# A change to a kernel

A Trainium2 kernel in Tile. Each change is traced through the code before it is run; then its result is given, and at the end why.

## The inputs

From the reference program:

~~~python
D_MODEL = 1024
BATCH = 1
SEQ = 512
DEPTH = 2
DEC_BATCH = 8
DEC_SEQ = 8
PAST_LEN = 4096
PAGE_SIZE = 128
N_A_LAYERS = DEPTH // 2
N_B_LAYERS = DEPTH - N_A_LAYERS
D_RNN = D_MODEL
N_RNN_BLOCKS = 8
RNN_BLOCK = D_RNN // N_RNN_BLOCKS
CONV_WIDTH = 4
RG_C = 8.0
HEAD_DIM = 64
N_HEADS = D_MODEL // HEAD_DIM
N_KV_HEADS = 4
GROUP = N_HEADS // N_KV_HEADS
WINDOW = 128
ROT_DIM = HEAD_DIM // 4
ROPE_THETA = 500000.0
D_FF = ((8 * D_MODEL + 3 * 256 - 1) // (3 * 256)) * 256
EPS = 1e-6
NEG_INF = -1e30
kernel_name = 'yoco_rglru_swa_sink_adaln_step'
_drawn_inputs = setup_inputs
def setup_inputs(seed: int = 0) -> dict:
    key = jax.random.key(seed)
    ks = iter(jax.random.split(key, 32))
    f32 = jnp.float32
    D = D_MODEL
    def nrm(shape, scale):
        return jax.random.normal(next(ks), shape, f32) * scale
    u = jax.random.uniform(next(ks), (N_A_LAYERS, D_RNN), f32, 0.9, 0.999)
    a0 = u ** (1.0 / RG_C)
    rnn_lambda = jnp.log(a0) - jnp.log1p(-a0)
    return {
        'x_prompt': nrm((BATCH, SEQ, D), 1.0),
        'x_sample': nrm((DEC_BATCH, DEC_SEQ, D), 1.0),
        'c_prompt': nrm((BATCH, D), 1.0),
        'c_sample': nrm((DEC_BATCH, D), 1.0),
        'state_conv': nrm((N_A_LAYERS, DEC_BATCH, CONV_WIDTH - 1, D_RNN), 1.0),
        'state_h': nrm((N_A_LAYERS, DEC_BATCH, D_RNN), 0.5),
        'cache_k': nrm((DEC_BATCH, WINDOW, N_KV_HEADS, HEAD_DIM), 1.0),
        'cache_v': nrm((DEC_BATCH, WINDOW, N_KV_HEADS, HEAD_DIM), 1.0),
        'ada_w': nrm((DEPTH, D, 6 * D), 0.5 * D ** -0.5),
        'ada_b': nrm((DEPTH, 6 * D), 0.05),
        'norm_g': 1.0 + nrm((DEPTH, 2, D), 0.02),
        'rnn_w_in': nrm((N_A_LAYERS, D, 2 * D_RNN), D ** -0.5),
        'rnn_conv_w': nrm((N_A_LAYERS, CONV_WIDTH, D_RNN), CONV_WIDTH ** -0.5),
        'rnn_conv_b': nrm((N_A_LAYERS, D_RNN), 0.02),
        'rnn_gate_w': nrm((N_A_LAYERS, N_RNN_BLOCKS, RNN_BLOCK, 2 * RNN_BLOCK), RNN_BLOCK ** -0.5),
        'rnn_gate_b': nrm((N_A_LAYERS, N_RNN_BLOCKS, 2 * RNN_BLOCK), 0.1),
        'rnn_lambda': rnn_lambda,
        'rnn_w_out': nrm((N_A_LAYERS, D_RNN, D), D_RNN ** -0.5),
        'kv_ada_w': nrm((D, 2 * D), 0.5 * D ** -0.5),
        'kv_ada_b': nrm((2 * D,), 0.05),
        'kv_norm_g': 1.0 + nrm((D,), 0.02),
        'w_kv': nrm((D, 2 * N_KV_HEADS * HEAD_DIM), D ** -0.5),
        'attn_w_q': nrm((N_B_LAYERS, D, N_HEADS * HEAD_DIM), D ** -0.5),
        'attn_sinks': nrm((N_B_LAYERS, N_HEADS), 1.0),
        'attn_w_o': nrm((N_B_LAYERS, N_HEADS * HEAD_DIM, D), (N_HEADS * HEAD_DIM) ** -0.5),
        'ffn_w_in': nrm((DEPTH, D, 2 * D_FF), D ** -0.5),
        'ffn_w_out': nrm((DEPTH, D_FF, D), D_FF ** -0.5),
        'final_g': 1.0 + nrm((D,), 0.02),
    }
def setup_inputs(seed=0):
    import zlib
    import numpy as np
    out = dict(_drawn_inputs(seed))
    spreads = {}
    factors = {'norm_g': 2.831, 'kv_norm_g': 8.84, 'attn_sinks': 8.0, 'final_g': 9.779}
    for name, (base, spread) in spreads.items():
        noise = np.random.default_rng([zlib.crc32(name.encode()), seed]).standard_normal(out[name].shape)
        drawn = base * np.exp(spread * noise) if base else spread * noise
        out[name] = __import__('jax').numpy.asarray(drawn.astype(out[name].dtype))
    for name, factor in factors.items():
        out[name] = (out[name] * factor).astype(out[name].dtype)
    return out
~~~

## The kernel

This version passes the check below. Parts that the changes do not touch are left out, as marked.

~~~python
import math
from collections import deque
from contextlib import ExitStack
import numpy as np
import concourse.bass as bass
import concourse.tile as tile
from concourse import mybir
from concourse.masks import make_identity
from concourse._compat import with_exitstack
F32 = mybir.dt.float32
F32R = mybir.dt.float32r
BF16 = mybir.dt.bfloat16
AF = mybir.ActivationFunctionType
ALU = mybir.AluOpType
AX = mybir.AxisListType
P = 128
D = 1024
KC = D // P
DFF = 2816
NF = DFF // P
NB = 8
NT = 8
HP = 256
HC = 288
CW = 300
XW = 303
EPS = 1e-6
# ... lines 28 to 33 stand in the diff
KVSH, KVSC = 6, 7
L1 = 8
TABLES = [("exp", {"Exp", "Tanh"}), ("sigmoid", {"Sigmoid", "Tanh"}), ("sqrt", {"Sqrt"}),
          ("gelu", {"Gelu_apprx_tanh", "Tanh"}), ("silu", {"Silu", "Tanh"})]
FREE_FUNCS = {"Identity", "Copy", "Square"}
def _free(ap):
    n = 1
    for _, c in ap.ap[1:]:
# ... lines 42 to 67 left out
        for name, args, kw in self.chain:
# ... lines 69 to 72 left out
class Recorder:
    def __init__(self, shadow):
        self.shadow = shadow
        self.ops = []
# ... lines 77 to 79 left out
        self.order = {}
        self.bias = 0
# ... lines 82 to 93 left out
        hi = o
        for st, c in ap.ap[1:]:
            hi += abs(st) * (c - 1)
        return ap.tensor.name, p0, p0 + ap.ap[0][1], o * size, (hi + 1) * size
    def add(self, eng, emit, cost, outs, ins, func=None, lat=0):
        op = Op()
        op.i = len(self.ops)
        op.prio = op.i + self.bias
        op.eng, op.emit, op.cost, op.func, op.lat = eng, emit, cost, func, lat
        op.preds, op.succ, op.allocs, op.tiles = set(), [], [], set()
        for ap, wr in [(x, False) for x in ins] + [(x, True) for x in outs]:
            if str(ap.space).endswith(bass.MemoryType.DRAM):
                continue
            n, p0, p1, lo, hi = self.region(ap)
            if _is_psum(ap):
                p0, p1, lo, hi = 0, P, 0, 2048
            op.tiles.add(n)
            h = self.hist.setdefault(n, [])
            if n in self.kind_of and n not in op.allocs:
                op.allocs.append(n)
            keep = []
            for e in h:
                q, ewr, a0, a1, b0, b1 = e
                if (wr or ewr) and q is not op and a0 < p1 and p0 < a1 and b0 < hi and lo < b1:
                    op.preds.add(q)
                    if wr and p0 <= a0 and a1 <= p1 and lo <= b0 and b1 <= hi:
                        continue
                keep.append(e)
            keep.append((op, wr, p0, p1, lo, hi))
            self.hist[n] = keep
        self.ops.append(op)
        return op
    def schedule(self):
        import bisect
        last = {}
# ... lines 129 to 153 left out
        def alloc_time(op, now):
            t = 0.0
            for n in op.allocs:
# ... lines 157 to 159 left out
                sl = slots[k]
# ... lines 161 to 165 left out
                if o[nxt[k]] != n:
                    if len(sl) <= self.kinds[k][1]:
                        return None
                    u = sorted(sl)[self.kinds[k][1]]
                else:
                    u = min(sl)
                t = max(t, u)
            return t
        def lat(p, op):
            if p.eng == op.eng:
# ... lines 176 to 201 stand in the diff
            if best is None:
                raise RuntimeError("no instruction can go: " + str({e: [(o.i, o.allocs) for _, _, o in avail[e][:3]] for e in engs}) + str({k: len(v) for k, v in slots.items()}))
            _, s, op, sw = best
# ... lines 205 to 211 stand in the diff
                    continue
                k = self.kind_of[n]
                c = [u for u in slots[k] if u <= s] or slots[k]
                slots[k].remove(max(c) if c is not slots[k] else min(c))
                got.add(n)
            op.start = s
            if op.lat:
                free[e] = s + op.cost
# ... lines 220 to 224 left out
            for n in op.tiles:
                if n in last:
                    last[n] -= 1
                    rel_at[n] = max(rel_at[n], op.end)
                    if last[n] == 0:
                        slots[self.kind_of[n]].append(rel_at[n] + 100)
            for q in op.succ:
                q.npred -= 1
                q.ready = max(q.ready, op.end + lat(op, q))
# ... lines 234 to 239 stand in the diff
SAME = {"PE": 0.0, "DVE": 60.0, "ACT": 60.0, "POOL": 60.0, "SP": 0.0}
CROSS = {"PE": 200.0, "DVE": 150.0, "ACT": 150.0, "POOL": 150.0, "SP": 0.0}
class Engine:
    def __init__(self, rec, eng, obj):
        self.rec, self.eng, self.obj = rec, eng, obj
    def __getattr__(self, name):
        def call(*args, **kw):
            self.record(name, args, kw)
        return call
    def record(self, name, args, kw):
        eng, obj = self.eng, self.obj
        outs, ins, vals = [], [], list(args) + list(kw.values())
        isap = lambda v: hasattr(v, "ap") and hasattr(v, "tensor")
        first = kw["out"] if "out" in kw else args[0]
        outs.append(first)
        if isap(kw.get("accum_out")):
            outs.append(kw["accum_out"])
        ins = [v for v in vals if isap(v) and not any(v is o for o in outs)]
        f = max([_free(x) for x in outs + ins])
        scal = len([x for x in ins if _free(x) == 1 and len(x.ap) <= 2 and f > 1])
        ps_ = any(_is_psum(x) for x in ins)
        func, lat = None, 0
        if name == "matmul":
            if kw.get("start") is not True:
# ... lines 264 to 270 stand in the diff
            src = args[1]
            n = max(_free(first) * first.ap[0][1], _free(src) * src.ap[0][1])
            cost, lat = (460.0 if eng == "SP" else 1020.0), n * 4 / 360.0 + 5
        elif eng == "ACT":
            cost = (52 if ps_ else 94) + 0.8333 * f + (0, 90, 187)[min(scal, 2)]
            func = str(args[2]).split(".")[-1] if name == "activation" else "Copy"
        elif eng == "DVE":
            if name == "reciprocal":
                cost = 62 + 6.28 * f
            elif name == "memset":
                cost = 20 + 0.5 * f
            else:
# ... lines 283 to 289 stand in the diff
                cost = 260 + 3.33 * f if scal else 95 + 1.05 * f
            else:
                cost = 120 + 3.3 * min(f, 32) + max(f - 32, 0) * 1.1
        self.rec.add(eng, lambda: getattr(obj, name)(*map(real, args), **{k: real(v) for k, v in kw.items()}), cost, outs, ins, func, lat)
class Slots:
    def __init__(self, rec, pool, kind, w, bufs, dt=F32, reserve=2):
        self.rec, self.pool, self.kind, self.w, self.bufs, self.dt, self.reserve = rec, pool, kind, w, bufs, dt, reserve
# ... lines 297 to 306 left out
    def done(self):
        self.kind.live -= 1
@with_exitstack
def trunk_kernel(ctx, tc, a):
    nc = tc.nc
    rec = Recorder(a["shadow"])
    V, S, G, T, Q = (Engine(rec, n, o) for n, o in (("DVE", nc.vector), ("ACT", nc.scalar), ("POOL", nc.gpsimd), ("PE", nc.tensor), ("SP", nc.sync)))
    cp = ctx.enter_context(tc.tile_pool(name="cp", bufs=1))
    pmm = ctx.enter_context(tc.tile_pool(name="pmm", bufs=7, space=bass.MemoryType.PSUM))
    pada = ctx.enter_context(tc.tile_pool(name="pada", bufs=1, space=bass.MemoryType.PSUM))
    def const(shape, name, dt=F32):
        return cp.tile(shape, dt, tag=name, name=name)
    cnt = [0]
    def ps(pool=pmm, tag="mm"):
        cnt[0] += 1
        return rec.tile(pool, tag, 7 if tag == "mm" else 1, 3 if tag == "mm" else 0, [P, 512], F32, f"{tag}{cnt[0]}")
    def aux():
        return ps()
    x = [const([P, KC, HC], f"x{h}") for h in range(2)]
    hkind = [Slots(rec, cp, f"h{h}", KC * 2 * HC, 1) for h in range(2)]
    raws = Slots(rec, cp, "raw", D, NRAW)
    whs = Slots(rec, cp, "wh", D, 2 * NHI, F32R)
    regs = Slots(rec, cp, "reg", 5120, 1)
    sl = Slots(rec, cp, "sl", SLOT, NSL)
    ta = Slots(rec, cp, "ta", SLOT, NTA)
    tb = Slots(rec, cp, "tb", SLOT, NTB)
# ... lines 333 to 342 stand in the diff
    shT = const([P, NB, KC], "shT")
    xtail = const([P, KC, 3], "xtail")
    cvo = const([P, 2, 4, 3, KC], "cvo")
# ... lines 346 to 359 stand in the diff
    c9 = raws()
    cst = [c9.f[0:9, 0:512], c9.f[0:9, 512:1024]]
    for q in range(2):
        Q.dma_start(cst[q][0:1, :], a["c_prompt"][:, q * 512 : q * 512 + 512])
        Q.dma_start(cst[q][1:9, :], a["c_sample"][:, q * 512 : q * 512 + 512])
    vb = [sl() for _ in range(6)]
# ... lines 366 to 379 left out
    adar = regs()
    xt = [adar.f[:, t * D : (t + 1) * D] for t in range(5)]
    for t in (0, 1, 4, 2, 3):
        if t < 4:
            Q.dma_start(xt[t], a["x_prompt"][0, t * P : (t + 1) * P, :])
        else:
            Q.dma_start(xt[t][0:64, :], a["x_sample"].rearrange("b t d -> (b t) d"))
    for q in range(2):
        S.activation(cst[q], cst[q], AF.Silu)
# ... lines 389 to 405 stand in the diff
    cbT = vecT[:, 72:80]
    gbT = vecT[:, 80:96].rearrange("p (n t) -> p n t", t=2)
    lamT = vecT[:, 96:104]
    for t in (0, 1, 4, 2, 3):
        if t < 4:
            for q in range(2):
                pt = aux()
# ... lines 413 to 415 left out
                dst = x[t // 2][:, 4 * q : 4 * q + 4, (t % 2) * P : (t % 2) * P + P]
                src = pt.rearrange("p (k n) -> p k n", k=4)
# ... lines 418 to 421 left out
        else:
            pt = aux()
            for c in range(KC):
                T.transpose(pt[:, c * 64 : (c + 1) * 64], xt[t][0:64, c * P : (c + 1) * P], ident[0:64, 0:64])
            src = pt.rearrange("p (c n) -> p c n", c=KC)
            for h in range(2):
                V.tensor_copy(x[h][:, :, HP:HC], src[:, :, 32 * h : 32 * h + 32])
    def vectors():
        pt = aux()
        T.transpose(pt[:, 0:96], v1[0:96, :], ident[0:96, 0:96])
        T.transpose(pt[:, 128:160], v6[0:32, :], ident[0:32, 0:32])
        V.tensor_copy(abT[:, 0:96], pt[:, 0:96])
        V.tensor_copy(vecT[:, 0:32], pt[:, 128:160])
    def vectors_rest():
        pt = aux()
# ... lines 437 to 439 left out
        pt = aux()
# ... lines 441 to 450 left out
    def decay_rates():
        tw = sl()
        z, neg, msk, scl, p_, w_, w2, s_ = [tw.f[:, 8 * i : 8 * i + 8] for i in range(8)]
        V.tensor_scalar(hgb[:], vecT[:, 80:96], 0.5, None, ALU.mult)
        V.tensor_scalar(neg, lamT, -1.0, None, ALU.mult)
        V.tensor_tensor(z, lamT, neg, ALU.max)
        V.tensor_scalar(z, z, 87.0, None, ALU.min)
        V.memset(scl, 1.0)
        for kk in (64, 32, 16, 8, 4, 2, 1):
            V.tensor_scalar(msk, z, kk * math.log(2.0), None, ALU.is_ge)
            V.scalar_tensor_tensor(z, msk, -kk * math.log(2.0), z, ALU.mult, ALU.add)
# ... lines 462 to 569 stand in the diff
        return mods[:, g, c, 1 + 4 * h : 5 + 4 * h].unsqueeze(2).to_broadcast([P, 4, NT])
    def v48(t):
        return t.rearrange("p (b t) -> p b t", b=4)
    def square(h, c):
        if c == 0:
            S.activation(acc[h][:], x[h][:, c, :], AF.Square)
        else:
            s = ta()
# ... lines 578 to 626 stand in the diff
    class Unit:
        def __init__(self, kc, srcs):
            self.kc, self.srcs, self.raw, self.hi, self.lo = kc, srcs, None, None, None
            self.left = 2
    units = []
# ... lines 632 to 645 left out
        u.hi, u.lo = whs(), whs()
# ... lines 647 to 658 left out
    def unit_cols(w, c0, k0=0, kc=KC):
        src = w[k0 * P : (k0 + kc) * P, c0 : c0 + P].rearrange("(k p) n -> p k n", p=P)
        u = Unit(kc, [(ALL, slice(0, kc), ALL, src)])
        units.append(u)
        return u
    def product(o, u, ops, first=True, last=True):
        n = u.kc
        hi, lo = u.hi.r, u.lo.r
        for k in range(n):
            xh, xl = ops[k]
            ks = slice(k * P, (k + 1) * P)
# ... lines 670 to 672 left out
    class Job:
        def __init__(self, cost, run, need=(), drops=(), after=None):
            self.cost, self.run, self.need, self.drops, self.after = cost, run, need, drops, after
    jobs = []
    def linear(u, ops, evac, after=None):
        def run(h):
            o = ps()
            product(o[:, 0:HC], u, ops(h))
            evac(h, o)
        jobs.append(Job(0.369 * u.kc, run, (u,), (u,), after))
    def residual(h, o, c, g, last):
        xp, xs = x[h][:, c, 0:HP], v48(x[h][:, c, HP:HC])
        V.scalar_tensor_tensor(xp, o[:, 0:HP], mp(g, c), xp, ALU.mult, ALU.add)
        t = ta()
        V.tensor_tensor(v48(t.f[:, 0:32]), v48(o[:, HP:HC]), msam(g, c, h), ALU.mult)
        G.tensor_tensor(xs, xs, v48(t.f[:, 0:32]), ALU.add)
        t.done()
        if last:
            square(h, c)
    RN = [[None] * KC, [None] * KC]
# ... lines 693 to 701 stand in the diff
                G.tensor_copy(b[:, 0:3], xtail[:, c, :])
            S.copy(b[:, 3 : 3 + HP], o[:, 0:HP])
            sam = b[:, 259:303].rearrange("p (b t) -> p b t", t=11)
            S.copy(sam[:, :, 3:11], v48(o[:, HP:HC]))
            G.tensor_copy(sam[:, :, 0:3], scv[:, h, :, :, c])
            if h == 0:
                G.tensor_copy(xtail[:, c, :], b[:, 256:259])
            else:
                G.tensor_copy(pco[:, :, c], b[:, 256:259])
            G.tensor_copy(cvo[:, h, :, :, c], sam[:, :, 8:11])
            y = s1.f[:, 0:CW]
# ... lines 713 to 774 stand in the diff
                G.tensor_copy(hA[:, c : c + 1], s0.f[:, 255:256])
            else:
                G.tensor_copy(ho[:, 64 + c : 65 + c], s0.f[:, 255:256])
            G.tensor_copy(
# ... lines 779 to 786 stand in the diff
        T.transpose(t[0:96, 0:P], cvo[:, 0].rearrange("p b w c -> p (b w c)"), ident[:])
        T.transpose(t[0:96, P : 2 * P], cvo[:, 1].rearrange("p b w c -> p (b w c)"), ident[:])
        T.transpose(t[0:24, 2 * P : 3 * P], pco.rearrange("p w c -> p (w c)"), ident[:])
        T.transpose(t[0:72, 3 * P : 4 * P], ho[:], ident[:])
        V.tensor_copy(s.f[0:96, 0:256], t[0:96, 0:256])
        V.tensor_copy(s.f[0:24, 256:384], t[0:24, 256:384])
        V.tensor_copy(s.f[0:72, 384:512], t[0:72, 384:512])
        for h in range(2):
            G.dma_start(a["sample_conv"][0, 4 * h : 4 * h + 4].rearrange("b w (r p) -> (b w r) p", p=P), s.f[0:96, h * P : (h + 1) * P])
        G.dma_start(a["prompt_conv"][0, 0].rearrange("w (r p) -> (w r) p", p=P), s.f[0:24, 256:384])
# ... lines 797 to 807 stand in the diff
            V.tensor_tensor(v[:, 0:HP], v[:, 0:HP], s0.f[:, 0:HP], ALU.mult)
            V.tensor_tensor(v48(v[:, HP:HC]), v48(v[:, HP:HC]),
                            s0.f[:, 259:303].rearrange("p (b t) -> p b t", t=11)[:, :, 0:8], ALU.mult)
            RN[h][c] = sl(F32R), sl(F32R)
            split(RN[h][c][0].r[:, 0:HC], RN[h][c][1].r[:, 0:HC], v)
# ... lines 813 to 820 stand in the diff
            modulated_h(h, gsc, gsh)
        return f
    def rnn_done(h):
# ... lines 824 to 829 stand in the diff
            unit_cols(a["rnn_w_out"][0], m * P),
            lambda h: [(s0.r[:, 0:HC], s1.r[:, 0:HC]) for s0, s1 in RN[h]],
            lambda h, o, m=m: residual(h, o, m, G1, True),
            rnn_done if m == KC - 1 else None,
        )
    def ffn(l, g, after):
# ... lines 836 to 841 left out
        def evac_up(f):
            def run(h, o):
# ... lines 844 to 854 left out
        def outs(f0, n, last):
            def ops(h):
# ... lines 857 to 1019 left out
    def new_stat():
        nstat[0] += 1
        return stat[nstat[0] % 4]
# ... lines 1023 to 1086 left out
    OS = [None, None]
# ... lines 1088 to 1092 left out
    def attn_sample(bl):
        def run(h):
# ... lines 1095 to 1124 left out
            def second():
# ... lines 1126 to 1139 left out
                for j in range(2):
                    r = slice(64 * j, 64 * j + 64)
                    dst = OS[h].f[r, 0:256].rearrange("p (g l b t) -> p g l b t", g=2, l=4, b=4)[:, :, :, bl, :]
                    src = av[r, 0:P].rearrange("p (g j l t) -> p g j l t", g=2, j=2, l=4)[:, :, j]
# ... lines 1144 to 1148 left out
    def attn_fin(h):
        flush(0)
        src = OS[h].f[:, 0:256].rearrange("p (c n) -> p c n", c=KC)
# ... lines 1152 to 1155 left out
        def __init__(self, cost, fa, fb, after=None):
# ... lines 1157 to 1172 left out
        linear(u, hops, lambda h, o, m=m: residual(h, o, m, L1 + G1, True), norm_h(L1 + SC2, L1 + SH2) if m == KC - 1 else None)
    Y = [None, None]
    yt = [None, None]
    def final_chunk(h, c):
# ... lines 1177 to 1180 left out
        t = aux()
        for b in range(2):
            T.transpose(t[:, b * P : (b + 1) * P], x[h][:, c, b * P : (b + 1) * P], ident[:])
        T.transpose(t[0:32, 2 * P : 3 * P], x[h][:, c, HP:HC], ident[:])
        cs = slice(c * P, (c + 1) * P)
        S.copy(yt[h][0][:, cs], t[:, 0:P])
        V.tensor_copy(yt[h][1][:, cs], t[:, P : 2 * P])
# ... lines 1188 to 1237 stand in the diff
    n = len(jobs)
    while ib < n:
        if ia < n and ca - cb_ < LAG:
            j = jobs[ia]
            miss = [u for u in j.need if u.hi is None]
            if len(miss) + nhi[0] <= NHI:
                for _ in miss:
# ... lines 1245 to 1250 left out
                ca += j.cost
                ia += 1
                load_more()
                if nconv[0] < len(units) and nhi[0] < NHI and nload[0] > nconv[0]:
# ... lines 1255 to 1266 stand in the diff
        j.run(1)
        if j.after:
            j.after(1)
        for u in j.drops:
            drop(u)
        cb_ += j.cost
# ... lines 1273 to 1315 left out
def kernel(**inputs):
# ... lines 1317 to 1320 left out
    data = {name: np.ascontiguousarray(inputs[name]) for name in _INS}
# ... lines 1322 to 1330 left out
    aps["shadow"] = [other.tile_pool(name="shadow", bufs=1).__enter__(),
                     other.tile_pool(name="shadowp", bufs=1, space=bass.MemoryType.PSUM).__enter__()]
# ... lines 1333 to 1336 left out
~~~

## The check

Each version is built for the chip and then run in the instruction-level simulator with its race detector on. The run must end, and the outputs must be finite and agree with the reference within bounds. A version can fail by a data race, a semaphore race, a deadlock, NaN or inf, wrong values, a read of memory that it has not written, or a refusal by the build. The simulator fills memory that was never written with NaN and refuses most reads of bytes that still belong to an earlier tile. Tile gives a tile its slot at its first write; tiles of one tag take their slots in the order in which the code first writes them, while other ready work may be reordered; a deadlock over slots is found when the kernel is built. The race detector takes semaphore waits and drains, with what follows from them, as order. Queue order serves between TensorE's matmuls and transposes, except in the row-tile case below; on another engine it does not order a compute instruction's write after an earlier compute instruction's read, whatever the distance. It also counts as data races, when nothing orders them, two engines on one PSUM bank and 32-partition quadrant, reads included; two matmuls from different row tiles of one tiling mode into one bank and quadrant; and two Pool instructions in which different Q7 cores both read or both write the same 16 partitions, the cores being counted from each operand's start partition. A wait on an engine's compute instruction covers its earlier compute instructions. Most reads of SBUF or PSUM bytes last written under another tensor's name are refused, padding included.

## Change 1, to the kernel above

~~~diff
--- before.py
+++ after.py
@@ -28,6 +28,12 @@
 SLOT = 304
 LAG = 9.5
 NHI = 5
+ADA = 0.56
+SWW = 2500.0
+BETA = 1.0
+SPW = 100
+RNN = "x0 x1 x2 g0 g1 x3 y0 y1 x4 g2 g3 x5 y2 y3 x6 g4 g5 x7 y4 y5 g6 g7 y6 y7"
+LOOK = {"PE": 24, "DVE": 24, "ACT": 24, "POOL": 24, "SP": 24}
 NRAW = 3
 NSL, NTA, NTB, NTD = 37, 5, 5, 5
 SH1, SC1, G1, SH2, SC2, G2 = range(6)
@@ -176,26 +182,35 @@
                 return SAME[p.eng]
             return CROSS[p.eng]
         n_left = len(self.ops)
+        sp = deque(o.i for o in self.ops if o.eng == "SP")
+        done = set()
         while n_left:
             best = None
+            while sp and sp[0] in done:
+                sp.popleft()
+            sp_next = sp[0] if sp else 0
             for e in engs:
                 f = free[e]
                 pick = None
                 seen = 0
                 for pr, i, op in avail[e]:
+                    if e == "SP" and i > sp_next + SPW:
+                        break
                     at = alloc_time(op, f) if op.allocs else 0.0
                     if at is None:
                         seen += 1
-                        if seen > 24:
+                        if seen > LOOK[e]:
                             break
                         continue
                     s = max(f, op.ready, at)
                     sw = e == "ACT" and op.func and op.func not in FREE_FUNCS and (table[0] is None or op.func not in TABLES[table[0]][1])
-                    key = (max(s, f + 1e-9), 1 if sw else 0, pr) if s > f else (f, 1 if sw else 0, pr)
+                    if sw:
+                        s = max(s, f + 1283)
+                    key = (s + (SWW if sw else 0) + BETA * pr, pr)
                     if pick is None or key < pick[0]:
                         pick = (key, s, op, sw)
                     seen += 1
-                    if seen > 24:
+                    if seen > LOOK[e]:
                         break
                 if pick and (best is None or pick[1] < best[1]):
                     best = pick
@@ -205,7 +220,6 @@
             e = op.eng
             avail[e].remove((op.prio, op.i, op))
             if sw:
-                s += 1283
                 table[0] = next(j for j, (_, fs) in enumerate(TABLES) if op.func in fs)
             for n in op.allocs:
                 if n in got:
@@ -234,6 +248,7 @@
                 if q.npred == 0:
                     push(q)
             out.append(op)
+            done.add(op.i)
             n_left -= 1
         out.sort(key=lambda o: (o.start, o.i))
         return out
@@ -264,7 +279,9 @@
                 ins.append(first)
             n = _free(first)
             dt = args[2].dtype
-            cost = max(n, 256) / 2.4 + 3 if dt == F32R else (25 if dt == BF16 else max(213.0, n * 4 / 2.4))
+            cost = max(n, 256) / 2.4 + 3 if dt == F32R else max(213.0, n * 4 / 2.4)
+            if first.ap[0][1] == 32 and args[1].ap[0][1] == P and n >= P:
+                cost = n / 2.4 + 30
         elif name == "transpose":
             cost = 107.0
         elif name == "dma_start":
@@ -283,7 +300,7 @@
                 cost = 67 + 1.0417 * f + (61 if scal and name == "scalar_tensor_tensor" else 0)
         else:
             if name == "tensor_tensor":
-                cost = 145 + 2.11 * f
+                cost = 145 + (165 if ALU.pow in vals else 2.11) * f
             elif name == "memset":
                 cost = 35 + 0.83 * f
             elif name == "tensor_scalar":
@@ -333,10 +350,11 @@
     td = Slots(rec, cp, "td", SLOT, NTD)
     ident = const([P, P], "ident")
     ones = const([P, P], "ones")
-    eps = const([P, 1], "eps")
     mods = const([P, 14, KC, 9], "mods")
     acc = [const([P, HC], f"acc{h}") for h in range(2)]
     rstd = acc
+    tst = [const([P, 6], f"tst{h}") for h in range(2)]
+    mhalf = const([P, 4], "mhalf")
     abT = const([P, 112], "abT")
     vecT = const([P, 104], "vecT")
     scv = const([P, 2, 4, 3, KC], "scv")
@@ -346,14 +364,15 @@
     pco = const([P, 3, KC], "pco")
     ho = const([P, 72], "ho")
     hA = const([P, KC], "hA")
-    sT = const([P, KC, 9], "sT")
-    cb = const([P, KC, 27], "cb", BF16)
+    cz = const([P, KC, 32], "cz")
     sp2 = const([P, KC], "sp2")
     nsp4 = const([P, KC], "nsp4")
     hgb = const([P, 16], "hgb")
     make_identity(nc, ident)
     nc.gpsimd.memset(ones[:], 1.0)
-    nc.gpsimd.memset(eps[:], EPS)
+    nc.gpsimd.memset(mhalf[:], -0.5)
+    for t in tst:
+        nc.gpsimd.memset(t[:], 1.0)
     def split(hi, lo, v):
         S.copy(hi, v)
         V.tensor_tensor(lo, v, hi.bitcast(F32), ALU.subtract)
@@ -389,17 +408,9 @@
     pt = aux()
     for k in range(KC):
         T.transpose(pt[:, k * 16 : k * 16 + 9], cst[k // 4][:, (k % 4) * P : (k % 4) * P + P], ident[0:9, 0:9])
-    V.tensor_copy(sT[:], pt[:, 0:128].rearrange("p (k s) -> p k s", k=KC)[:, :, 0:9])
     c9.done()
-    cst_ = whs()
-    cs3 = cst_.r.rearrange("p (k n) -> p k n", k=KC)
-    csf = cst_.f.rearrange("p (k n) -> p k n", k=KC)
-    G.memset(csf, 0.0)
-    split(cs3[:, :, 0:9], cs3[:, :, 9:18], sT[:])
-    for j in range(3):
-        V.tensor_copy(cb[:, :, 9 * j : 9 * j + 9], sT[:])
-        if j < 2:
-            V.tensor_tensor(sT[:], sT[:], cb[:, :, 9 * j : 9 * j + 9], ALU.subtract)
+    G.memset(cz[:], 0.0)
+    V.tensor_copy(cz[:, :, 0:9], pt[:, 0:128].rearrange("p (k s) -> p k s", k=KC)[:, :, 0:9])
     ngT = vecT[:, 0:32].rearrange("p (l n c) -> p l n c", l=2, n=2)
     kvgT = vecT[:, 32:40]
     cwT = vecT[:, 40:72].rearrange("p (w c) -> p w c", w=4)
@@ -462,108 +473,79 @@
             V.tensor_scalar(w_, msk, -1.0, 1.0, ALU.mult, ALU.add)
             V.scalar_tensor_tensor(w_, msk, 2.0 ** -kk, w_, ALU.mult, ALU.add)
             V.tensor_tensor(scl, scl, w_, ALU.mult)
-            yield
         V.memset(p_, 1.0)
         for n in range(11, 0, -1):
             V.scalar_tensor_tensor(p_, p_, -1.0 / n, z, ALU.mult, ALU.mult)
             V.tensor_scalar(p_, p_, 1.0, None, ALU.add)
-            if n % 2 == 0:
-                yield
         V.tensor_tensor(p_, p_, scl, ALU.mult)
         V.tensor_scalar(w_, p_, 2.0, None, ALU.add)
         V.reciprocal(w_, w_)
         V.tensor_tensor(w_, w_, p_, ALU.mult)
         V.tensor_tensor(w2, w_, w_, ALU.mult)
-        yield
         V.memset(s_, 1.0 / 17)
         for n in range(15, 0, -2):
             V.tensor_tensor(s_, s_, w2, ALU.mult)
             V.tensor_scalar(s_, s_, 1.0 / n, None, ALU.add)
-            if n % 4 == 1:
-                yield
         V.scalar_tensor_tensor(s_, s_, 2.0, w_, ALU.mult, ALU.mult)
         V.scalar_tensor_tensor(s_, neg, 0.0, s_, ALU.max, ALU.add)
         V.tensor_scalar(sp2[:], s_, 2.0, None, ALU.mult)
         V.tensor_scalar(nsp4[:], s_, -4.0, None, ALU.mult)
         tw.done()
-    def triple(t):
-        return t[:, 0:1024], t[:, 1024:2048], t[:, 2048:2560].bitcast(BF16)
-    adas = [hkind[h]() for h in range(2)]
-    ada_bufs = [triple(adar.f[:, 0:2560]), triple(adar.f[:, 2560:5120])]
-    start_raw = [t.f[:, 2048 * i : 2048 * i + 2048] for t in adas for i in range(2)]
-    def ada_src(g, c):
+    def ada_src(g, c, n, k0):
+        rows = slice(k0 * P, (k0 + 4) * P)
         if g in (KVSH, KVSC):
             o = (g - 6) * D + c * P
-            return a["kv_ada_w"][:, o : o + P]
+            return a["kv_ada_w"][rows, o : o + n].rearrange("(k p) n -> p k n", p=P)
         l, w = (0, g) if g < 6 else (1, g - L1)
-        return a["ada_w"][l][:, w * D + c * P : w * D + c * P + P]
-    order = [(g, c) for g in (SC1, SH1, G1, SC2, SH2, G2, KVSC, KVSH) for c in range(KC)]
-    order += [(L1 + g, c) for g in (SC1, SH1, G1, SC2, SH2, G2) for c in range(KC)]
+        o = w * D + c * P
+        return a["ada_w"][l][rows, o : o + n].rearrange("(k p) n -> p k n", p=P)
     gains = {SC1: ngT[:, 0, 0], SC2: ngT[:, 0, 1], KVSC: kvgT, L1 + SC1: ngT[:, 1, 0], L1 + SC2: ngT[:, 1, 1]}
-    def ada_load(u, bufs, n):
-        g, c = order[u]
-        Q.dma_start(bufs[n][0].rearrange("p (k n) -> p k n", k=KC), ada_src(g, c).rearrange("(k p) n -> p k n", p=P))
-    def tops(t):
-        return t.bitcast(BF16).rearrange("p (n two) -> p n two", two=2)[:, :, 1]
-    def ada_split(u, bufs, n, eng):
-        w, r1, w3 = bufs[n]
-        eng.tensor_tensor(r1, w, tops(w), ALU.subtract)
-        V.tensor_tensor(w3, r1, tops(r1), ALU.subtract)
-    ada_ps = [None]
-    def ada_mm(u, bufs, n):
-        g, c = order[u]
-        if c == 0:
-            ada_ps[0] = ps(pada, "ada")
-        o = ada_ps[0]
-        w, r1, w3 = bufs[n]
-        parts = (tops(w), tops(r1), w3)
-        for k in range(KC):
-            for j, p in enumerate(parts):
-                T.matmul(o[:, 32 * c : 32 * c + 27], p[:, k * P : (k + 1) * P], cb[:, k, :],
-                         start=(k == 0 and j == 0), stop=(k == KC - 1 and j == 2))
-        if c == KC - 1:
-            ada_evac(g, o, 0, KC, 3)
-    def ada_evac(g, o, c0, n, t):
+    def ada_part(o, w, q):
+        for j in range(4):
+            T.matmul(o[32 * j : 32 * j + 32, :], cz[:, 4 * q + j, :], w[:, j, :], start=q == 0, stop=q == 1)
+    def ada_sum(g, c0, n, o):
+        t = aux()
+        for i in range(0, n, 2):
+            s = ta()
+            S.copy(s.f[:, 0:256], o[:, i * P : i * P + 256])
+            for j in range(2):
+                T.transpose(t[:, (i + j) * P : (i + j + 1) * P], s.f[:, j * P : (j + 1) * P], ident[:])
+            s.done()
         m = mods[:, g, c0 : c0 + n]
-        V.tensor_reduce(
-            m, o[:, 32 * c0 : 32 * (c0 + n)].rearrange("p (c n) -> p c n", c=n)[:, :, 0 : 9 * t].rearrange("p c (t b) -> p c b t", t=t),
-            AX.X, ALU.add,
-        )
+        V.tensor_reduce(m, t[:, 0 : n * P].rearrange("p (c t b) -> p c b t", c=n, t=4)[:, :, 0:9, :], AX.X, ALU.add)
         ab = g * KC + c0 if g < 6 else (96 + (g - 6) * KC + c0 if g < L1 else 48 + (g - L1) * KC + c0)
         bias = abT[:, ab : ab + n]
         V.tensor_tensor(m, m, bias.unsqueeze(2).to_broadcast([P, n, 9]), ALU.add)
         if g in gains:
             V.scalar_tensor_tensor(m, m, 1.0, gains[g][:, c0 : c0 + n].unsqueeze(2).to_broadcast([P, n, 9]), ALU.add, ALU.mult)
     def ada_start():
-        o = ps(pada, "ada")
-        vectors()
-        nbuf = len(start_raw)
-        seq = [(g, c) for c in range(0, KC, 2) for g in (SC1, SH1)]
-        for i, (g, c) in enumerate(seq):
-            w = start_raw[i % nbuf].rearrange("p (k n) -> p k n", k=KC)
-            src = a["ada_w"][0][:, g * D + c * P : g * D + c * P + 2 * P]
-            Q.dma_start(w, src.rearrange("(k p) n -> p k n", p=P))
-            acc_ = ps()
-            for q in range(2):
-                hi, lo = whs(), whs()
-                rw = start_raw[i % nbuf][:, q * D : (q + 1) * D]
-                S.copy(hi.r, rw)
-                (G if (2 * i + q) % 3 == 1 else V).tensor_tensor(lo.r, rw, hi.f, ALU.subtract)
-                for k in range(4):
-                    ks = slice(k * 2 * P, (k + 1) * 2 * P)
-                    for j, part in enumerate((hi, lo)):
-                        T.matmul(acc_[:, 0 : 2 * P], cs3[:, 4 * q + k, :], part.r[:, ks], start=(q == 0 and k == 0 and j == 0),
-                                 stop=(q == 1 and k == 3 and j == 1))
-                hi.done()
-                lo.done()
-            t = ta()
-            S.copy(t.f[0:18, 0:256], acc_[0:18, 0:256])
-            og = o[:, 0:256] if g == SC1 else o[:, 256:512]
-            for j in range(2):
-                T.transpose(og[:, 32 * (c + j) : 32 * (c + j) + 18], t.f[0:18, j * P : (j + 1) * P], ident[0:18, 0:18])
-            t.done()
-            ada_evac(g, og, c, 2, 2)
-        cst_.done()
+        for c in range(0, KC, 2):
+            for g in (SC1, SH1):
+                o = ps()
+                for q in range(2):
+                    b = whs(F32)
+                    w = b.f.rearrange("p (k n) -> p k n", k=4)
+                    Q.dma_start(w, ada_src(g, c, 2 * P, 4 * q))
+                    ada_part(o[:, 0 : 2 * P], w, q)
+                    b.done()
+                ada_sum(g, c, 2, o)
+    seq = [(g, c) for g in (G1, SC2, SH2, G2, KVSC, KVSH) + tuple(L1 + g for g in (SC1, SH1, G1, SC2, SH2, G2)) for c in (0, 4)]
+    ada_next, ada_ps = [0], [None]
+    ada_bufs = [adar.f[:, 2048 * i : 2048 * i + 2048].rearrange("p (k n) -> p k n", k=4) for i in range(2)]
+    def ada_step():
+        u = ada_next[0]
+        if u < 2 * len(seq):
+            g, c = seq[u // 2]
+            Q.dma_start(ada_bufs[u % 2], ada_src(g, c, 4 * P, 4 * (u % 2)))
+        if 1 <= u <= 2 * len(seq):
+            v = u - 1
+            if v % 2 == 0:
+                ada_ps[0] = ps(pada, "ada")
+            ada_part(ada_ps[0], ada_bufs[v % 2], v % 2)
+            if v % 2:
+                ada_sum(*seq[v // 2], 4, ada_ps[0])
+        ada_next[0] += 1
+        return u == 2 * len(seq)
     def mp(g, c):
         return mods[:, g, c, 0:1]
     def msam(g, c, h):
@@ -578,49 +560,47 @@
             S.activation(s.f[:, 0:HC], x[h][:, c, :], AF.Square)
             V.tensor_tensor(acc[h][:], acc[h][:], s.f[:, 0:HC], ALU.add)
             s.done()
+    TOK = [slice(0, P), slice(P, 2 * P), slice(2 * P, HC)]
     def stats(h):
         pt = aux()
-        T.matmul(pt[:, 0:HC], ones[:], acc[h][:], start=True, stop=True)
-        rstd_of(h, pt)
-    def rstd_of(h, pt):
-        S.activation(rstd[h][:], pt[:, 0:HC], AF.Sqrt, bias=eps[:], scale=1.0 / D)
-        V.reciprocal(rstd[h][:], rstd[h][:])
-    def modulated(h, gsc, gsh, dst, sam=None):
+        st, rs = tst[h][:, 0:3], tst[h][:, 3:6]
+        for t, ts in enumerate(TOK):
+            T.matmul(pt[0 : ts.stop - ts.start, t : t + 1], acc[h][:, ts], ones[:, 0:1], start=True, stop=True)
+        V.tensor_scalar(st[:, 0:2], pt[:, 0:2], 1.0 / D, EPS, ALU.mult, ALU.add)
+        V.tensor_scalar(st[0:32, 2:3], pt[0:32, 2:3], 1.0 / D, EPS, ALU.mult, ALU.add)
+        G.tensor_tensor(rs, st, mhalf[:, 0:3], ALU.pow)
+        dg = ta()
+        o = aux()
+        for t, ts in enumerate(TOK):
+            n = ts.stop - ts.start
+            if t == 1:
+                S.activation(dg.f[0:n, ts], ident[0:n, 0:n], AF.Copy, scale=rs[0:n, t : t + 1])
+            else:
+                V.tensor_scalar(dg.f[0:n, ts], ident[0:n, 0:n], rs[0:n, t : t + 1], None, ALU.mult)
+            T.matmul(o[:, ts], ones[0:n, :], dg.f[0:n, ts], start=True, stop=True)
+        dg.done()
+        S.copy(rstd[h][:], o[:, 0:HC])
+    def modulated(h, gsc, gsh, dst):
         for c in range(KC):
-            hi, lo = [y[:, 0:HP] for y in dst(c)]
+            hi, lo = dst(c)
             t, u = ta(), tb()
-            n, v = t.f[:, 0:HP], u.f[:, 0:HP]
+            n, v = t.f[:, 0:HC], u.f[:, 0:HC]
             e = G if c % 3 == 2 else V
-            e.tensor_tensor(n, x[h][:, c, 0:HP], rstd[h][:, 0:HP], ALU.mult)
-            S.activation(v, n, AF.Identity, bias=mp(gsh, c), scale=mp(gsc, c))
+            e.tensor_tensor(n, x[h][:, c, :], rstd[h][:], ALU.mult)
+            S.activation(v[:, 0:HP], n[:, 0:HP], AF.Identity, bias=mp(gsh, c), scale=mp(gsc, c))
+            e.tensor_tensor(v48(v[:, HP:HC]), v48(n[:, HP:HC]), msam(gsc, c, h), ALU.mult)
+            e.tensor_tensor(v48(v[:, HP:HC]), v48(v[:, HP:HC]), msam(gsh, c, h), ALU.add)
             S.copy(hi, v)
             e.tensor_tensor(lo, v, hi.bitcast(F32), ALU.subtract)
             t.done()
             u.done()
-        t = tb()
-        y = t.f[:, 0:256].rearrange("p (c n) -> p c n", c=KC)
-        rs = rstd[h][:, HP:HC].unsqueeze(1).to_broadcast([P, KC, 32])
-        G.tensor_tensor(y, x[h][:, :, HP:HC], rs, ALU.mult)
-        def b4(t):
-            return t.rearrange("p c (b t) -> p c b t", b=4)
-        bc = lambda g: mods[:, g, :, 1 + 4 * h : 5 + 4 * h].unsqueeze(3).to_broadcast([P, KC, 4, NT])
-        G.tensor_tensor(b4(y), b4(y), bc(gsc), ALU.mult)
-        G.tensor_tensor(b4(y), b4(y), bc(gsh), ALU.add)
-        if sam is None:
-            for c in range(KC):
-                hi, lo = dst(c)
-                G.tensor_copy(hi[:, HP:HC], y[:, c, :])
-                G.tensor_tensor(lo[:, HP:HC], y[:, c, :], hi[:, HP:HC].bitcast(F32), ALU.subtract)
-        else:
-            split(sam[0], sam[1], y)
-        t.done()
     H = [None, None]
     def h4r(h):
         return H[h].r.rearrange("p (c s n) -> p c s n", c=KC, s=2)
     def modulated_h(h, gsc, gsh):
         H[h] = hkind[h](F32R)
         v = h4r(h)
-        modulated(h, gsc, gsh, lambda c: (v[:, c, 0, :], v[:, c, 1, :]), (v[:, :, 0, HP:HC], v[:, :, 1, HP:HC]))
+        modulated(h, gsc, gsh, lambda c: (v[:, c, 0, :], v[:, c, 1, :]))
     def hops(h):
         v = h4r(h)
         return [(v[:, k, 0, :], v[:, k, 1, :]) for k in range(KC)]
@@ -693,9 +673,10 @@
     w_in = a["rnn_w_in"][0]
     def evac_xr(c):
         def f(h, o):
-            s0, s1 = sl(), sl()
-            RN[h][c] = (s0, s1, sl())
-            b = s0.f
+            b_ = td()
+            s1 = sl()
+            RN[h][c] = s1
+            b = b_.f
             if h == 0:
                 G.memset(b[:, 0:3], 0.0)
             else:
@@ -713,62 +694,50 @@
             S.activation(y, b[:, 0:CW], AF.Identity, bias=cbT[:, c : c + 1], scale=cwT[:, 0, c : c + 1])
             for w in range(1, 4):
                 V.scalar_tensor_tensor(y, b[:, w : w + CW], cwT[:, w, c : c + 1], y, ALU.mult, ALU.add)
+            b_.done()
         return f
-    for c in range(KC):
-        linear(unit_cols(w_in, c * P), hops, evac_xr(c))
     gw = a["rnn_gate_w"][0]
     ug = [Unit(KC, [(ALL, slice(0, KC), ALL, gw[:, :, t * P : (t + 1) * P].rearrange("n p d -> p n d"))]) for t in range(2)]
-    units.extend(ug)
-    def gates(c0):
+    def gates(c):
         def run(h):
-            for c in range(c0, c0 + 2):
-                s0, s1 = RN[h][c][:2]
-                xc = s1.f[:, 0:CW]
-                xh, xl = ta(F32R), tb(F32R)
-                S.copy(xh.r[:, 0:CW], xc)
-                G.tensor_tensor(xl.r[:, 0:CW], xc, xh.f[:, 0:CW], ALU.subtract)
-                ks = slice(c * P, (c + 1) * P)
-                os_ = []
-                for u in ug:
-                    o = ps()[:, 0:CW]
-                    hi, lo = u.hi.r, u.lo.r
-                    T.matmul(o, hi[:, ks], xh.r[:, 0:CW], start=True, stop=False)
-                    T.matmul(o, hi[:, ks], xl.r[:, 0:CW], start=False, stop=False)
-                    T.matmul(o, lo[:, ks], xh.r[:, 0:CW], start=False, stop=True)
-                    os_.append(o)
-                xh.done()
-                xl.done()
-                r, i = ta(), tb()
-                sa = RN[h][c][2]
-                S.activation(r.f[:, 0:CW], os_[0], AF.Tanh, bias=hgb[:, 2 * c : 2 * c + 1], scale=0.5)
-                S.activation(i.f[:, 0:CW], os_[1], AF.Tanh, bias=hgb[:, 2 * c + 1 : 2 * c + 2], scale=0.5)
-                S.activation(s0.f[:, 0:CW], r.f[:, 0:CW], AF.Tanh, bias=sp2[:, c : c + 1], scale=sp2[:, c : c + 1])
-                S.activation(sa.f[:, 0:CW], r.f[:, 0:CW], AF.Exp, bias=nsp4[:, c : c + 1], scale=nsp4[:, c : c + 1])
-                G.tensor_scalar(sa.f[:, 0:CW], sa.f[:, 0:CW], 1.0, 1.0, ALU.mult, ALU.add)
-                V.scalar_tensor_tensor(xc, i.f[:, 0:CW], 1.0, xc, ALU.add, ALU.mult)
-                r.done()
-                i.done()
-        return run
-    def pads(y):
-        return y[:, 256:300].rearrange("p (b t) -> p b t", t=11)[:, :, 2]
-    def scans(h):
-        for c in range(KC):
-            s0, s1, sa = RN[h][c]
-            t, ix, b = s0.f[:, 0:CW], s1.f[:, 0:CW], sa.f[:, 0:CW]
-            q_, d_ = ta(), tb()
-            sq, d = q_.f[:, 0:CW], d_.f[:, 0:CW]
-            S.activation(sq, t, AF.Sqrt)
-            V.scalar_tensor_tensor(d, t, 1.0, b, ALU.add, ALU.mult)
-            G.tensor_scalar(d, d, -0.5, 2.0, ALU.mult, ALU.add)
-            V.tensor_tensor(b, b, d, ALU.mult)
-            V.scalar_tensor_tensor(sq, sq, 0.5, ix, ALU.mult, ALU.mult)
-            V.tensor_tensor(sq, sq, b, ALU.mult)
+            s1 = RN[h][c]
+            xc = s1.f[:, 0:CW]
+            xh, xl = ta(F32R), tb(F32R)
+            S.copy(xh.r[:, 0:CW], xc)
+            G.tensor_tensor(xl.r[:, 0:CW], xc, xh.f[:, 0:CW], ALU.subtract)
+            ks = slice(c * P, (c + 1) * P)
+            os_ = []
+            for u in ug:
+                o = ps()[:, 0:CW]
+                hi, lo = u.hi.r, u.lo.r
+                T.matmul(o, hi[:, ks], xh.r[:, 0:CW], start=True, stop=False)
+                T.matmul(o, lo[:, ks], xh.r[:, 0:CW], start=False, stop=False)
+                T.matmul(o, hi[:, ks], xl.r[:, 0:CW], start=False, stop=True)
+                os_.append(o)
+            xh.done()
+            xl.done()
+            s0, sa = sl(), sl()
+            RN[h][c] = s0
+            r_, i_ = ta(), tb()
+            r, i, t, b = [y.f[:, 0:CW] for y in (r_, i_, s0, sa)]
+            S.activation(r, os_[0], AF.Tanh, bias=hgb[:, 2 * c : 2 * c + 1], scale=0.5)
+            S.activation(i, os_[1], AF.Tanh, bias=hgb[:, 2 * c + 1 : 2 * c + 2], scale=0.5)
+            S.activation(t, r, AF.Tanh, bias=sp2[:, c : c + 1], scale=sp2[:, c : c + 1])
+            S.activation(b, r, AF.Exp, bias=nsp4[:, c : c + 1], scale=nsp4[:, c : c + 1])
+            G.tensor_scalar(b, b, 1.0, 1.0, ALU.mult, ALU.add)
+            V.scalar_tensor_tensor(xc, i, 1.0, xc, ALU.add, ALU.mult)
+            S.activation(r, t, AF.Sqrt)
+            V.scalar_tensor_tensor(i, t, 1.0, b, ALU.add, ALU.mult)
+            G.tensor_scalar(i, i, -0.5, 2.0, ALU.mult, ALU.add)
+            V.tensor_tensor(b, b, i, ALU.mult)
+            V.scalar_tensor_tensor(r, r, 0.5, xc, ALU.mult, ALU.mult)
+            V.tensor_tensor(r, r, b, ALU.mult)
             G.tensor_scalar(b, b, 1.0, -1.0, ALU.mult, ALU.add)
             G.memset(pads(b), 0.0)
-            G.tensor_copy(pads(sq), shT[:, 4 * h : 4 * h + 4, c])
-            V.tensor_tensor_scan(s0.f[:, 0:CW], b, sq, 0.0 if h == 0 else hA[:, c : c + 1], ALU.mult, ALU.add)
-            q_.done()
-            d_.done()
+            G.tensor_copy(pads(r), shT[:, 4 * h : 4 * h + 4, c])
+            V.tensor_tensor_scan(t, b, r, 0.0 if h == 0 else hA[:, c : c + 1], ALU.mult, ALU.add)
+            r_.done()
+            i_.done()
             s1.done()
             sa.done()
             if h == 0:
@@ -779,8 +748,9 @@
                 ho[:, 0:64].rearrange("p (b c) -> p b c", c=KC)[:, 4 * h : 4 * h + 4, c],
                 s0.f[:, 259:303].rearrange("p (b t) -> p b t", t=11)[:, :, 7],
             )
-        if h == 1:
-            state_out()
+        return run
+    def pads(y):
+        return y[:, 256:300].rearrange("p (b t) -> p b t", t=11)[:, :, 2]
     def state_out():
         s = raws()
         t = aux()
@@ -797,11 +767,9 @@
         G.dma_start(a["sample_h"][0].rearrange("b (r p) -> (b r) p", p=P), s.f[0:64, 384:512])
         G.dma_start(a["prompt_h"][0, 0].rearrange("(r p) -> r p", p=P), s.f[64:72, 384:512])
         s.done()
-    for c0 in range(0, KC, 2):
-        jobs.append(Job(1.5, gates(c0), ug if c0 == 0 else (), ug if c0 == 6 else (), scans if c0 == 6 else None))
     def evac_yg(c):
         def f(h, o):
-            s0 = RN[h][c][0]
+            s0 = RN[h][c]
             t = ta()
             v = t.f[:, 0:HC]
             S.activation(v, o[:, 0:HC], AF.Gelu_apprx_tanh)
@@ -813,8 +781,18 @@
             s0.done()
             t.done()
         return f
-    for c in range(KC):
-        linear(unit_cols(w_in, D + c * P), hops, evac_yg(c))
+    seq_ = RNN.split()
+    for i, w in enumerate(seq_):
+        c = int(w[1:])
+        if w[0] == "x":
+            linear(unit_cols(w_in, c * P), hops, evac_xr(c))
+        elif w[0] == "y":
+            linear(unit_cols(w_in, D + c * P), hops, evac_yg(c))
+        else:
+            first, last = ug[0] not in units, not any(v[0] == "g" for v in seq_[i + 1 :])
+            if first:
+                units.extend(ug)
+            jobs.append(Job(0.75, gates(c), ug if first else (), ug if last else ()))
     def norm_h(gsc, gsh):
         def f(h):
             stats(h)
@@ -824,6 +802,8 @@
         for s0, s1 in RN[h]:
             s0.done()
             s1.done()
+        if h == 1:
+            state_out()
         norm_h(SC2, SH2)(h)
     for m in range(KC):
         linear(
@@ -1188,50 +1168,36 @@
         S.copy(yt[h][2][0:32, cs], t[0:32, 2 * P : 3 * P])
     def final_norm(h):
         pt = aux()
-        st = new_stat()
+        st, rs = tst[h][:, 0:3], tst[h][:, 3:6]
         gfin = Y[h][:, 3 * D : 4 * D]
+        for t, ts in enumerate(TOK):
+            T.matmul(pt[0 : ts.stop - ts.start, t : t + 1], acc[h][:, ts], ones[:, 0:1], start=True, stop=True)
+        V.tensor_scalar(st[:, 0:2], pt[:, 0:2], 1.0 / D, EPS, ALU.mult, ALU.add)
+        V.tensor_scalar(st[0:32, 2:3], pt[0:32, 2:3], 1.0 / D, EPS, ALU.mult, ALU.add)
+        G.tensor_tensor(rs, st, mhalf[:, 0:3], ALU.pow)
         for t in range(3):
             n = P if t < 2 else 32
-            T.matmul(pt[0:n, 2 * t : 2 * t + 1], acc[h][:, t * P : t * P + n], ones[:, 0:1], start=True, stop=True)
-            sd, rs = st[0:n, t : t + 1], st[0:n, 4 + t : 5 + t]
-            S.activation(sd, pt[0:n, 2 * t : 2 * t + 1], AF.Sqrt, bias=eps[0:n, :], scale=1.0 / D)
-            V.reciprocal(rs, sd)
             y = yt[h][t][0:n, :]
-            V.scalar_tensor_tensor(y, y, rs, gfin[0:n, :], ALU.mult, ALU.mult)
+            V.scalar_tensor_tensor(y, y, rs[0:n, t : t + 1], gfin[0:n, :], ALU.mult, ALU.mult)
             if t < 2:
                 Q.dma_start(a["y_prompt"][0, h * HP + t * P : h * HP + (t + 1) * P, :], y)
             else:
                 Q.dma_start(a["y_sample"][4 * h : 4 * h + 4].rearrange("b t d -> (b t) d"), y)
     ffn(1, L1 + G2, final_norm)
     for h in range(2):
-        pt = ps()
         for c in range(KC):
-            s = ta()
-            S.activation(s.f[:, 0:HC], x[h][:, c, :], AF.Square)
-            T.matmul(pt[:, 0:HC], ones[:], s.f[:, 0:HC], start=c == 0, stop=c == KC - 1)
-            s.done()
-        rstd_of(h, pt)
-    nstart = 16
+            square(h, c)
+        stats(h)
+    vectors()
     ada_start()
     vectors_rest()
     for h in range(2):
-        adas[h].done()
         modulated_h(h, SC1, SH1)
-    ada_next = [nstart]
     setup = [False]
-    def ada_step():
-        u = ada_next[0]
-        if u < len(order):
-            ada_load(u, ada_bufs, u % 2)
-            ada_split(u, ada_bufs, u % 2, G)
-        if nstart <= u - 1 < len(order):
-            ada_mm(u - 1, ada_bufs, (u - 1) % 2)
-        if u <= len(order):
-            ada_next[0] += 1
-        elif not setup[0]:
-            setup[0] = True
-            attn_setup()
-    rates = decay_rates()
+    rec.bias = 500
+    decay_rates()
+    rec.bias = 0
+    pace = [0.0]
     load_more()
     ia = ib = 0
     ca = cb_ = 0.0
@@ -1255,12 +1221,13 @@
                     nxt = units[nconv[0]]
                     if ia < n and nxt in jobs[ia].need:
                         convert()
-                for _ in range(4):
-                    next(rates, None)
                 if j.need:
-                    ada_step()
-                    if ia % 8 == 0:
-                        ada_step()
+                    pace[0] += ADA
+                    while pace[0] >= 1 and not setup[0]:
+                        pace[0] -= 1
+                        if ada_step():
+                            setup[0] = True
+                            attn_setup()
                 continue
         assert ib < ia
         j = jobs[ib]
~~~

### Trace

1. Hunks in order.
 - Constants: ADA, SWW, BETA, SPW, RNN, LOOK.
 - `schedule`: SP window, new key, 1283 moved into `s`, `done`.
 - Costs only: matmul, Pool `pow`.
 - Constants: `eps`, `sT`, `cb` go; `tst` [P,6] x2, `mhalf` [P,4], `cz` [P,8,32] come.
 - `decay_rates` loses its yields. The adaLN path now uses fp32 matmuls in four column tiles, with `whs(F32)` and `adar` as buffers.
 - `stats` and `final_norm` rewritten with Pool `pow`; `modulated` rewritten.
 - RNN jobs interleaved; `td`, `sl`, `ta`, `tb` tags; `state_out` moved.
 - Start-up and pacing: `square`, `vectors()`, `pace`.

2. Scheduler. Can `i > sp_next + SPW` starve the loop? `sp[0]` is the earliest SP operation not yet done. Its predecessors have smaller indices, so none of them is an SP operation beyond the window, and the head itself is never cut off. The `break` limits SP only. Adding 1283 to `s` before picking leaves `s` no earlier than `op.ready`, so emission still follows the dependencies. Slot order stays with `alloc_time`, which returns None when the reserve would be eaten. No cycle shows in the printed lines.

3. `cz`. `G.memset(cz[:], 0.0)` comes before `V.tensor_copy(cz[:, :, 0:9], ...)`; both are recorded on one tensor, so columns 9 to 31 are zero and written. `pt` is read at stride 16, columns 0:9, just where the transposes wrote.

4. `ada_part`. Stationary operand [128,32], moving `w[:, j, :]` [128,256] or [128,512], output `o[32*j : 32*j + 32, :]`. The output is at most 512 fp32, one bank. Could `start=q == 0` in tile j=1 clear the sum of j=0? The Trainium skill's PSUM page says first_mm clears the bank only over the quadrants written, and different column tiles may share a bank. Each j has its own quadrant. At q=1, start is False and adds to bits set at q=0. All four have K=128 from row 0, so there is one row tile. Starts 0/32/64/96 are legal column positions.

5. Is the sum right? `ada_src(g, c, n, 4*q)` takes rows 512q to 512q+511, and `w[:, j]` is chunk 4q+j, matching `cz[:, 4 * q + j]`. Quadrant j holds chunks j and 4+j. After transposing, the column is 32t+b; `(c t b)` with t=4 makes b 32, takes 0:9 and sums t. All eight chunks enter once. `s.f[:, 0:256]` fits SLOT 304; with n=4, i is 0 then 2, and t fills 512 columns.

6. Buffers. A `wh` slot is D=1024 floats, and 4 x 256 = 1024. `ada_bufs` covers 0:2048 and 2048:4096 of `adar`, inside 5120; the x rows there are transposed earlier in record order, so history orders the overwrite. In `ada_step`, u loads buffer u%2 and v=u-1 multiplies the other; load u+1 reuses v's buffer and the recorder holds a write-after-read edge.

7. Are `mods` written before they are read? There are 24 pairs, 48 loads, 49 steps. Pace is 0.56 per job with `need`. The RNN has 8 x, 8 y and one gate job with `need`: 17, so 9.52 gives 9 steps (v to 7). G1 is v 0..3, so `rnn_w_out` m=0 reads a finished G1. At m=7, before its own pace step, 24 jobs give 13.44: 13 steps, v to 11. SH2 is v 8..11, complete just when `norm_h(SC2, SH2)` needs it. G2 needs 17 steps, 31 jobs; the FFN up products come between. Set-up falls at job 88 (49.28). The old code took 98 steps at 1.125, about 87 jobs, so set-up stands about where it did. The FFN job list is left out.

8. `stats`. `pt[0:n, t:t+1]` is written for n=128,128,32, and the reads are `pt[:, 0:2]` and `pt[0:32, 2:3]`: no unwritten word. Later starts clear bits, not data. `st[32:128, 2]` holds the 1.0 of the memset, so `pow` sees no NaN. The Pool operands are SBUF, as required. Is `pow` a legal Pool operation? The Trainium skill does not say; the operand shapes are equal [128,3]. This remains a risk.

9. The broadcast: `ones[0:n, :]` against diagonal `dg`, giving the per-token factor on all partitions. Columns 0:128, 128:256, 256:288 are all written before `S.copy(rstd[h][:], o[:, 0:HC])`. Could K=32 and K=128 count as different row tiles of one mode? Both start at row 0 and the sizes differ, so no pair of distinct positions exists in one mode. `rstd` aliases `acc`, whose readers precede it. Copy with a [P,1] scale is an ACTIVATE pointer operand, which the ScalarE page allows.

10. `modulated`: `v[:, 0:HP]` by ACT, `v[:, HP:HC]` by e; both are in history before `S.copy(hi, v)`. GpSimd touches only SBUF here.

11. RNN order: x2, g0, g1, x3, y0 ... g6, g7, y6, y7. Every c has x, then g, then y. `RN[h][c]` goes s1, s0, pair. `b` is written 0:3, 3:259, 259:303, and the highest conv read ends at 303. In `gates`, `i` is reused after `xc` consumed it, and `r` after both readers. `hA` is written at h=0 before h=1 runs that job. `ug` joins `units` after x2, its place in job order.

12. Slots: does `ug` held to g7 block NHI=5? It takes 2, leaving 3; when A is blocked, B runs and drops units, and at ib=ia only 2 or 3 are live. `sl`: 16 for h=0 plus at most 16 for h=1 and a few temporaries, against 37. `td` is returned inside `evac_xr`.

13. `state_out` now follows all h=1 gates, so `ho`, `cvo`, `pco` are complete. `decay_rates()` runs after `vectors_rest()` and before any job; no yield remains, so the call executes. Visible users of `eps`, `sT` and `cb` are gone.

14. Space: `cz` adds 1024 bytes; `sT` and `cb` remove 720. The growth is a few hundred bytes, and the total cannot be formed.

15. `final_norm` takes `acc` before any overwrite, with rs rows 0:32 for t=2.

16. Forecast: nothing followed to a failure. The riskiest new access is the early read of `mods` at m=7, closed by 13 steps from `pace[0] += ADA`. Pool `pow` and left-out lines hold the residual risk. A pass is expected.

Verdict before the run: it passes the check (chance of passing: 76 in 100).

### Result

The version passed the check.

## Why change 1 passed

A near version read memory that it had not written, or went out of bounds:

~~~text
RuntimeError: Attempt to read data for sbuf tensor sp2_84 (id: 26) accessed memory that's uninitialized
~~~

From that version to this one:

~~~diff
--- before.py
+++ after.py
@@ -474,11 +474,8 @@
             V.scalar_tensor_tensor(w_, msk, 2.0 ** -kk, w_, ALU.mult, ALU.add)
             V.tensor_tensor(scl, scl, w_, ALU.mult)
-            yield
         V.memset(p_, 1.0)
         for n in range(11, 0, -1):
             V.scalar_tensor_tensor(p_, p_, -1.0 / n, z, ALU.mult, ALU.mult)
             V.tensor_scalar(p_, p_, 1.0, None, ALU.add)
-            if n % 2 == 0:
-                yield
         V.tensor_tensor(p_, p_, scl, ALU.mult)
         V.tensor_scalar(w_, p_, 2.0, None, ALU.add)
@@ -486,11 +483,8 @@
         V.tensor_tensor(w_, w_, p_, ALU.mult)
         V.tensor_tensor(w2, w_, w_, ALU.mult)
-        yield
         V.memset(s_, 1.0 / 17)
         for n in range(15, 0, -2):
             V.tensor_tensor(s_, s_, w2, ALU.mult)
             V.tensor_scalar(s_, s_, 1.0 / n, None, ALU.add)
-            if n % 4 == 1:
-                yield
         V.scalar_tensor_tensor(s_, s_, 2.0, w_, ALU.mult, ALU.mult)
         V.scalar_tensor_tensor(s_, neg, 0.0, s_, ALU.max, ALU.add)
@@ -788,5 +782,6 @@
             t.done()
         return f
-    for w in RNN.split():
+    seq_ = RNN.split()
+    for i, w in enumerate(seq_):
         c = int(w[1:])
         if w[0] == "x":
@@ -795,5 +790,5 @@
             linear(unit_cols(w_in, D + c * P), hops, evac_yg(c))
         else:
-            first, last = ug[0] not in units, w == RNN.split("g")[-1].split()[0].join(("g", ""))
+            first, last = ug[0] not in units, not any(v[0] == "g" for v in seq_[i + 1 :])
             if first:
                 units.extend(ug)
@@ -1200,5 +1195,7 @@
         modulated_h(h, SC1, SH1)
     setup = [False]
-    rates = decay_rates()
+    rec.bias = 500
+    decay_rates()
+    rec.bias = 0
     pace = [0.0]
     load_more()
@@ -1225,6 +1222,4 @@
                     if ia < n and nxt in jobs[ia].need:
                         convert()
-                for _ in range(4):
-                    next(rates, None)
                 if j.need:
                     pace[0] += ADA
~~~

The change moves the first reader of `sp2` forward. Before it, all eight x jobs preceded the gates; now `RNN` begins "x0 x1 x2 g0", so `gates(0)` is the fourth job. Its `S.activation(t, r, AF.Tanh, bias=sp2[:, c : c + 1], ...)` needs `sp2`, which only the end of `decay_rates` writes.

The near version kept the generator and `next(rates, None)` four times per job. Its yields are 7 + 5 + 1 + 4 = 17, so the eighteenth `next` writes `sp2`. Only 12 calls follow the three x jobs, so the read was recorded with no earlier write to depend on. The message names `sp2_84` uninitialized. `hgb`, written before the first yield, was safe. In the kernel before the change, eight x jobs gave 32 calls, which protected the same generator.

This version removes every yield and calls `decay_rates()` before the job loop. The recorder then has the write in `hist` when the read arrives. `rec.bias = 500` alters only `op.prio`; the predecessor edge stays. Both removals matter: with one yield left, the bare call would execute nothing.

The rule comes from the recorder's code and the message: the write must be recorded before its reader. The rewritten `last` test still selects g7, so it plays no part. The bytes the near read would find on a chip: not run.

The trace in hindsight. The forecast was right. Step 13 decided it: "no yield remains, so the call executes", with the call before any job. The recounts agree: 17 RNN jobs with `need` give 9 steps, 24 jobs give 13, and 49 steps need 88 jobs. Step 16 named the `mods` read at m=7 as riskiest and passed over `sp2`, whose margin the near run shows to be the one that broke. The result settles for the simulator the doubts on Pool `pow`, on column tiles sharing a bank and on K=32 beside K=128; it settles nothing of them for the chip. Step 7's FFN spacing, and step 12's slot counts, rested partly on left-out lines.

To carry over. When jobs are reordered around a generator advanced a few steps per job, count its yields against the jobs before the first reader of its last write. When it becomes a plain call, check that no yield is left and that the call is recorded before that reader.
